# A change to a kernel

A Trainium2 kernel in Tile for eight cores. Each change is traced through the code before it is run; then its result is given, and at the end why.

## The inputs

From the reference program:

~~~python
D_MODEL = 2048
BATCH = 1
SEQ = 512
DEPTH = 1
N_MIXERS = 3
EPS = 1e-6
GLA_HEADS = 4
GLA_DK = D_MODEL // 2
GLA_DV = D_MODEL
GLA_HK = GLA_DK // GLA_HEADS
GLA_HV = GLA_DV // GLA_HEADS
GLA_RANK = 16
GLA_TAU = 16.0
GLA_CHUNK = 64
GLA_IN = 2 * GLA_DK + 2 * GLA_DV + GLA_RANK
POOL_WINDOWS = (2, 4, 8, 16)
POOL_GROUPS = 4
POOL_GW = D_MODEL // POOL_GROUPS
DIFF_HEADS = 8
DIFF_HD = D_MODEL // DIFF_HEADS // 2
DIFF_VD = 2 * DIFF_HD
Q_BLOCK = 128
REL_BUCKETS = 32
REL_MAX_DIST = 128
FFN_HIDDEN = ((8 * D_MODEL + 3 * 256 - 1) // (3 * 256)) * 256
N_GLA = (DEPTH + 2) // N_MIXERS
N_POOL = (DEPTH + 1) // N_MIXERS
N_DIFF = DEPTH // N_MIXERS
kernel_name = "hybrid_gla_pool_diffattn_trunk"
_drawn_inputs = setup_float32
def setup_float32(seed: int = 0) -> dict:
    key = jax.random.key(0)
    ks = jax.random.split(key, 20)
    D = D_MODEL
    nrm = jax.random.normal
    out_scale = (2 * DEPTH) ** -0.5
    return {
        "x": nrm(ks[0], (BATCH, SEQ, D), jnp.float32),
        "norm_g": 1.0 + 0.02 * nrm(ks[1], (DEPTH, 2, D), jnp.float32),
        "gla_w_in": nrm(ks[2], (N_GLA, D, GLA_IN), jnp.float32) * D ** -0.5,
        "gla_w_a2": nrm(ks[3], (N_GLA, GLA_RANK, GLA_DK), jnp.float32) * GLA_RANK ** -0.5,
        "gla_b_a": 0.1 * nrm(ks[4], (N_GLA, GLA_DK), jnp.float32),
        "gla_g_norm": 1.0 + 0.02 * nrm(ks[5], (N_GLA, GLA_HV), jnp.float32),
        "gla_w_out": nrm(ks[6], (N_GLA, GLA_DV, D), jnp.float32) * GLA_DV ** -0.5 * out_scale,
        "pool_w": nrm(ks[7], (N_POOL, POOL_GROUPS, POOL_GW, POOL_GW), jnp.float32) * POOL_GW ** -0.5,
        "pool_scale": 1.0 + 0.1 * nrm(ks[8], (N_POOL, D), jnp.float32),
        "diff_w_in": nrm(ks[9], (N_DIFF, D, 3 * D), jnp.float32) * D ** -0.5,
        "diff_q_gain": 1.0 + 0.02 * nrm(ks[10], (N_DIFF, DIFF_HD), jnp.float32),
        "diff_k_gain": 1.0 + 0.02 * nrm(ks[11], (N_DIFF, DIFF_HD), jnp.float32),
        "diff_lambda": 0.1 * nrm(ks[12], (N_DIFF, 4, DIFF_HD), jnp.float32),
        "diff_sub_gain": 1.0 + 0.02 * nrm(ks[13], (N_DIFF, DIFF_VD), jnp.float32),
        "diff_w_out": nrm(ks[14], (N_DIFF, D, D), jnp.float32) * D ** -0.5 * out_scale,
        "rel_bias": 0.5 * nrm(ks[15], (REL_BUCKETS, 2 * DIFF_HEADS), jnp.float32),
        "ffn_w_gu": nrm(ks[16], (DEPTH, D, 2 * FFN_HIDDEN), jnp.float32) * D ** -0.5,
        "ffn_w_down": nrm(ks[17], (DEPTH, FFN_HIDDEN, D), jnp.float32) * FFN_HIDDEN ** -0.5 * out_scale,
    }
def setup_float32(seed=0):
    import zlib
    import numpy as np
    out = dict(_drawn_inputs(seed))
    spreads = {}
    factors = {'norm_g': 2.774, 'gla_b_a': 3.188, 'gla_g_norm': 6.643}
    for name, (base, spread) in spreads.items():
        noise = np.random.default_rng([zlib.crc32(name.encode()), seed]).standard_normal(out[name].shape)
        drawn = base * np.exp(spread * noise) if base else spread * noise
        out[name] = __import__('jax').numpy.asarray(drawn.astype(out[name].dtype))
    for name, factor in factors.items():
        out[name] = (out[name] * factor).astype(out[name].dtype)
    return out
def setup_inputs():
    return {k: jnp.asarray(v).astype(jnp.bfloat16) for k, v in setup_float32(0).items()}
~~~

## The kernel

This version passes the check below.

~~~python
import numpy as np
import concourse.bass as bass
from concourse import mybir
from concourse.replica_groups import get_hbm_peer
BF = mybir.dt.bfloat16
F32 = mybir.dt.float32
U8 = mybir.dt.uint8
ACT = mybir.ActivationFunctionType
ALU = mybir.AluOpType
ENG = mybir.EngineType
GROUPS = [list(range(8))]
EPS = 1e-6
D = 2048
KT = 16
FH = 5632
LEVELS = (128, 64, 32, 16)
REP = "R p f -> S p R f"
def input_shard_spec():
    return {
        "x": (None, "hbm", None),
    }
def _masks():
    s = np.arange(128)[:, None]
    t = np.arange(128)[None, :]
    m = np.zeros((128, 4, 128), np.uint8)
    for i, c in enumerate((64, 32, 16)):
        m[:, i, :] = (s // (2 * c) == t // (2 * c)) & (s % (2 * c) < c) & (t % (2 * c) >= c)
    m[:, 3, :] = (s // 16 == t // 16) & (s <= t)
    return m
def kernel(tc, ins, outs):
    nc = tc.nc
    x = ins["x"][0]
    w_in = ins["gla_w_in"][0]
    out = outs[0][0]
    perm = tc.sbuf_pool(name="perm", bufs=1)
    psum = tc.psum_pool(name="psum", bufs=1)
    order = tc.manual_schedule()
    with perm as pp, psum as ps, order:
        def mm(shape=(128, 512), dt=F32, name="mm"):
            return ps.tile(list(shape), dt, name=name, tag="mm", bufs=6)
        def sm(shape, dt, name):
            return ps.tile(shape, dt, name=name, tag="sm", bufs=2)
        recent = []
        def load(out_, in_, depth=None):
            d = nc.sync.dma_start(out=out_, in_=in_)
            if depth is not None and len(recent) >= depth:
                after(d, recent[-depth])
            recent.append(d)
            return d
        def after(a, b):
            tc.add_manual_dep(a.ins, b.ins.name,
                              mybir.DependencyInfo(mybir.DependencyClass.Sync, mybir.DependencyReason.DATA),
                              reason="dma order")
        with tc.sbuf_pool(name="ph1", bufs=1) as p1:
            xn = [p1.tile([128, 1024], BF, name=f"xn{j}", tag="kb2", bufs=4) for j in range(4)]
            rows = p1.tile([16, 128], BF, name="rows")
            def xload(j):
                c, i = divmod(j, 2)
                eng = nc.scalar if j == 2 else nc.sync
                eng.dma_start(out=xn[j][:], in_=x[i * 128:(i + 1) * 128, c * 1024:(c + 1) * 1024])
            xload(0)
            xload(1)
            identf = pp.tile([128, 128], F32, name="identf")
            identb = pp.tile([128, 128], BF, name="identb")
            onesf = pp.tile([128, 256], F32, name="onesf")
            nc.scalar.dma_start(out=rows[0:16, :], in_=ins["norm_g"][0, 0, :].rearrange("(k p) -> k p", p=128))
            nc.gpsimd.memset(onesf[:, 0:128], 1.0)
            nc.gpsimd.affine_select(out=identf[:], in_=onesf[:, 0:128], pattern=[[-1, 128]], compare_op=ALU.is_equal,
                                    fill=0.0, base=0, channel_multiplier=1)
            xload(2)
            warm = pp.tile([128, 512], BF, name="warm")
            nc.vector.memset(warm[:], 0.0)
            nc.vector.tensor_copy(identb[:], identf[:])
            pid = nc.sync.partition_id()
            h = nc.sync.snap(pid // 2)
            pidg = nc.gpsimd.partition_id()
            half = nc.gpsimd.snap(pidg % 2)
            peer = nc.gpsimd.snap((pidg + 1) % 2 + (pidg // 2) * 2)
            onesb = pp.tile([128, 128], BF, name="onesb")
            mhalf = pp.tile([128, 2], F32, name="mhalf")
            masks = pp.tile([128, 4, 128], U8, name="masks")
            cols = pp.tile([128, 16], F32, name="cols")
            colp = pp.tile([128, 8], F32, name="colp")
            wo = pp.tile([128, KT, 256], BF, name="wo")
            gua = pp.tile([128, KT, 2, 384], BF, name="gua")
            xr = pp.tile([128, 2, 512], BF, name="xr")
            x1h = pp.tile([128, 2, 2, 256], BF, name="x1h")
            oT = [[pp.tile([128, 8, 256], BF, name=f"oT{i}{c}") for c in range(2)] for i in range(2)]
            h2 = [[pp.tile([128, 8, 256], BF, name=f"h2_{i}{b}") for b in range(2)] for i in range(2)]
            sg = [pp.tile([128, 8, 2], F32, name=f"sg{i}") for i in range(2)]
            xT = p1.tile([128, KT, 256], BF, name="xT")
            wk = p1.tile([128, KT, 256], BF, name="wk")
            wq = p1.tile([128, KT, 256], BF, name="wq")
            wv = p1.tile([128, KT, 512], BF, name="wv")
            wr = p1.tile([128, KT, 512], BF, name="wr")
            wa = p1.tile([128, KT, 16], BF, name="wa")
            wa2 = p1.tile([16, 256], BF, name="wa2")
            rowp = p1.tile([8, 128], BF, name="rowp")
            xs = p1.tile([128, 512], BF, name="xs")
            S_rx = p1.tile([128, 1024], BF, name="S_rx")
            shared = [S_rx[:], xr[:]] + [t[:] for g in oT for t in g] + [t[:] for g in h2 for t in g] + [t[:] for t in sg]
            entry = tc.collective(replica_groups=GROUPS, shared_outs=shared, sems=8)
            cc = entry.__enter__()
            mkt = nc.inline_tensor(_masks(), name="c_masks")
            wiv = w_in.rearrange("(k p) c -> p k c", p=128)
            def wload(dst, base, n, parts):
                s = KT // parts
                for j in range(parts):
                    load(dst[:, j * s:(j + 1) * s, :], wiv[:, j * s:(j + 1) * s, bass.ds(base, n)])
            for q in range(4):
                load(wk[:, 4 * q:4 * q + 4, :], wiv[:, 4 * q:4 * q + 4, bass.ds(h * 256 + 1024, 256)])
                if q == 0:
                    xload(3)
            load(wa[:], wiv[:, :, 6144:6160])
            for b in range(2):
                nc.sync.dma_start(out=rowp[b:b + 1, :], in_=ins["norm_g"][0, 1:2, bass.ds(b * 1024 + pid * 128, 128)])
            nc.sync.dma_start(out=rowp[2:4, :], in_=ins["gla_b_a"][0, bass.ds(h * 256, 256)].rearrange("(k p) -> k p", p=128))
            nc.sync.dma_start(out=rowp[4:8, :], in_=ins["gla_g_norm"][0, :].rearrange("(k p) -> k p", p=128))
            nc.sync.dma_start(out=wa2[:], in_=ins["gla_w_a2"][0, :, bass.ds(h * 256, 256)])
            wload(wv, h * 512 + 2048, 512, 8)
            wload(wq, h * 256, 256, 2)
            for c in range(2):
                for j in range(2):
                    load(wr[:, 8 * j:8 * j + 8, c * 256:(c + 1) * 256],
                         wiv[:, 8 * j:8 * j + 8, bass.ds(h * 512 + 4096 + c * 256, 256)])
                if c == 0:
                    nc.sync.dma_start(out=masks[:], in_=mkt[:, :, :])
            wov = ins["gla_w_out"][0].rearrange("(k p) c -> p k c", p=128)
            guv = ins["ffn_w_gu"][0].rearrange("(k p) c -> p k c", p=128)
            def guload(dst, c0, n, js=range(4), first=None, gs=(0, 1)):
                for j in js:
                    for g in gs:
                        ks = slice(4 * j, 4 * j + 4)
                        d = load(dst[:, ks, g, :], guv[:, ks, bass.ds(pid * 704 + g * FH + c0, n)], 3)
                        if first is not None:
                            after(d, first)
                            first = None
            def load_rest(first):
                for j in range(2):
                    for b in range(2):
                        d = load(wo[:, 8 * j:8 * j + 8, b * 128:(b + 1) * 128],
                             wov[:, 8 * j:8 * j + 8, bass.ds(b * 1024 + pid * 128, 128)], 2)
                        if j == 0 and b == 1:
                            after(d, first)
                guload(gua, 0, 384, range(2))
                guload(gua, 0, 384, (2,), gs=(0,))
            nc.vector.memset(onesb[:], 1.0)
            nc.gpsimd.memset(onesf[:, 128:256], 1.0)
            nc.gpsimd.memset(mhalf[:], -0.5)
            c01 = p1.tile([128, 2], F32, name="c01")
            nc.gpsimd.memset(c01[:, 0:1], 0.0)
            nc.gpsimd.memset(c01[:, 1:2], 1.0)
            m01 = p1.tile([128, 1], F32, name="m01")
            nc.gpsimd.tensor_copy(m01[:], c01[:, bass.ds(half, 1)])
            scT = [p1.tile([128, 128], BF, name=f"scT{i}") for i in range(2)]
            for i in range(2):
                nc.gpsimd.memset(scT[i][:], 0.0)
            pw = mm(name="pw")
            for _ in range(5):
                nc.tensor.matmul(pw[:], warm[:, 0:128], warm[:], start=True, stop=True)
            E = p1.tile([128, 8, 512], BF, name="E")
            ssq = p1.tile([128, 4], F32, name="ssq")
            rstd = p1.tile([128, 2], F32, name="rstd")
            def square(j):
                nc.scalar.activation(E[:, 2 * j:2 * j + 2, :].rearrange("p a b -> p (a b)"), xn[j][:], ACT.Square,
                                     scale=D ** -0.5, accum_out=ssq[:, j:j + 1])
            def flip(j):
                c, i = divmod(j, 2)
                pt = [mm((128, n, 128), BF, "pt") for n in (5, 3)]
                for k in range(8):
                    nc.tensor.transpose(pt[k // 5][:, k % 5, :], xn[j][:, k * 128:(k + 1) * 128], identb[:])
                nc.vector.tensor_tensor(xT[:, 8 * c:8 * c + 5, i * 128:(i + 1) * 128], pt[0][:],
                                        cols[:, 8 * c:8 * c + 5].unsqueeze(2).to_broadcast([128, 5, 128]), ALU.mult)
                for k in range(5, 8):
                    nc.scalar.activation(xT[:, 8 * c + k, i * 128:(i + 1) * 128], pt[1][:, k - 5, :], ACT.Copy,
                                         scale=cols[:, 8 * c + k:8 * c + k + 1])
            def key(j, k0):
                for k in range(k0, k0 + 4):
                    nc.tensor.matmul(pk[j][:], wk[:, k, j * 128:(j + 1) * 128], xT[:, k, :],
                                     start=(k == 0), stop=(k == KT - 1))
            pc = sm([128, 16], BF, "pc")
            nc.tensor.transpose(pc[:], rows[:], identb[0:16, 0:16])
            nc.vector.tensor_copy(cols[:, 0:16], pc[:])
            square(0)
            flip(0)
            flip(1)
            flip(2)
            pk = [mm((128, 256), F32, "pk") for _ in range(2)]
            key(0, 0)
            key(1, 0)
            flip(3)
            square(1)
            square(2)
            nc.vector.scalar_tensor_tensor(E[:, 6:8, :].rearrange("p a b -> p (a b)"), xn[3][:], 1.0 / D, xn[3][:],
                                           ALU.mult, ALU.mult, accum_out=ssq[:, 3:4])
            for q in range(1, 4):
                for j in range(2):
                    key(j, 4 * q)
            nc.vector.tensor_tensor(rstd[:], ssq[:, 0:2], ssq[:, 2:4], ALU.add)
            nc.vector.tensor_scalar(rstd[:], rstd[:], EPS, None, ALU.add)
            nc.gpsimd.tensor_tensor(rstd[:], rstd[:], mhalf[:, 0:2], ALU.pow)
            for b in range(2):
                for i in range(2):
                    at = i * 256 + b * 128
                    nc.gpsimd.tensor_copy(xs[:, at:at + 128], xn[2 * b + i][:, bass.ds(peer * 128, 128)])
                    nc.gpsimd.tensor_copy(xr[:, bass.ds(half, 1), at:at + 128].rearrange("p o c -> p (o c)"),
                                          xn[2 * b + i][:, bass.ds(pidg * 128, 128)])
            dg = p1.tile([128, 2, 2, 128], BF, name="dg")
            rbc = p1.tile([128, 256], F32, name="rbc")
            pa = sm([128, 2, 16], F32, "pa")
            for i in range(2):
                for k in range(KT):
                    nc.tensor.matmul(pa[:, i, :], xT[:, k, i * 128:(i + 1) * 128], wa[:, k, :],
                                     start=(k == 0), stop=(k == KT - 1))
            alt = p1.tile([128, 2, 16], BF, name="alt")
            for i in range(2):
                nc.vector.tensor_scalar(alt[:, i, :], pa[:, i, :], rstd[:, i:i + 1], None, ALU.mult)
            def jit(t):
                return t.rearrange("p (i j t) -> p j i t", i=2, j=2)
            def role(t, c, u):
                return t.rearrange("p (J u c) -> p J u c", u=2, c=c)[:, :, u, :]
            kb = p1.tile([128, 512], BF, name="kb")
            qb = p1.tile([128, 512], BF, name="qb")
            vb = p1.tile([128, 2, 512], BF, name="vb", tag="kb2", bufs=4)
            QK = [p1.tile([128, 512], BF, name=f"QK{li}") for li in range(4)]
            Qd = p1.tile([128, 512], BF, name="Qd")
            Kd = p1.tile([128, 512], BF, name="Kd")
            qin = p1.tile([128, 512], BF, name="qin")
            kdec = p1.tile([128, 512], BF, name="kdec")
            pz = [sm([128, 256], F32, "pz") for _ in range(2)]
            za = p1.tile([128, 2, 256], F32, name="za")
            t1 = p1.tile([128, 2, 256], F32, name="t1")
            bS = p1.tile([128, 2, 256], F32, name="bS")
            blast = p1.tile([128, 2], F32, name="blast")
            bflat = bS[:].rearrange("p j t -> p (j t)")
            def value(i, k0, k1):
                for k in range(k0, k1):
                    nc.tensor.matmul(pv[i][:], xT[:, k, i * 128:(i + 1) * 128], wv[:, k, :],
                                     start=(k == 0), stop=(k == KT - 1))
            def value_out(i):
                nc.scalar.activation(vb[:, i, :], pv[i][:], ACT.Copy, scale=rstd[:, i:i + 1])
            pv = [mm(name="pv") for _ in range(2)]
            value(0, 0, 2)
            value(1, 0, 2)
            pal = sm([16, 256], BF, "pal")
            for i in range(2):
                nc.tensor.transpose(pal[:, i * 128:(i + 1) * 128], alt[:, i, :], identb[:])
            alr = p1.tile([16, 256], BF, name="alr")
            nc.vector.tensor_copy(alr[:], pal[:])
            pc2 = sm([128, 8], BF, "pc2")
            nc.tensor.transpose(pc2[:], rowp[:], identb[0:8, 0:8])
            nc.vector.tensor_copy(colp[:], pc2[:])
            value(0, 2, 4)
            for j in range(2):
                nc.tensor.matmul(pz[j][:], wa2[:, j * 128:(j + 1) * 128], alr[:], start=True, stop=True)
            for j in range(2):
                nc.vector.tensor_scalar(t1[:, 1 - j, :], pz[1 - j][:], colp[:, 3 - j:4 - j], 0.0, ALU.add, ALU.min)
                nc.scalar.activation(za[:, j, :], pz[j][:], ACT.Abs, bias=colp[:, 2 + j:3 + j])
            nc.scalar.activation(za[:], za[:], ACT.Exp, scale=-1.0)
            nc.scalar.activation(za[:], za[:], ACT.Ln, bias=1.0)
            dum = p1.tile([128, 1], F32, name="dum")
            nc.scalar.activation(dum[:], onesf[:, 0:1], ACT.Exp)
            for i in range(2):
                nc.vector.tensor_scalar(dg[:, 0, i, :], identf[:], rstd[:, i:i + 1], None, ALU.mult)
                nc.vector.scalar_tensor_tensor(dg[:, 1, i, :], identf[:], rstd[:, i:i + 1], dg[:, 0, i, :],
                                               ALU.mult, ALU.subtract)
            value(1, 2, 4)
            for k in (4, 6):
                value(0, k, k + 2)
                value(1, k, k + 2)
            prb = mm((128, 256), F32, "prb")
            for e in range(2):
                nc.tensor.matmul(prb[:], onesb[:], dg[:, e, :, :], start=(e == 0), stop=(e == 1))
            nc.vector.tensor_copy(rbc[:], prb[:])
            nc.vector.scalar_tensor_tensor(t1[:], t1[:], -160.0, za[:], ALU.max, ALU.subtract)
            for j in range(2):
                nc.vector.tensor_tensor_scan(bS[:, j, :], onesf[:], t1[:, j, :], 0.0, ALU.mult, ALU.add)
            nc.vector.tensor_scalar(blast[:], bS[:, :, 255], 1.0 / 16, None, ALU.mult)
            for j in range(2):
                nc.vector.tensor_tensor(jit(kb[:])[:, j, :, :], pk[j][:].rearrange("p (i t) -> p i t", i=2),
                                        rbc[:].rearrange("p (i t) -> p i t", i=2), ALU.mult)
            for k in range(8, KT, 2):
                value(0, k, k + 2)
                value(1, k, k + 2)
            def fac(n, src, scale):
                nc.scalar.activation(jit(E[:, n, :]), src.rearrange("p (j i t) -> p j i t", j=2, i=2), ACT.Exp, scale=scale)
            for j in range(2):
                nc.scalar.activation(jit(E[:, 7, :])[:, j, :, :], bS[:, j, :].rearrange("p (i t) -> p i t", i=2), ACT.Exp,
                                     scale=-1.0 / 16, bias=blast[:, j:j + 1])
            nc.vector.tensor_tensor(kdec[:], kb[:], E[:, 7, :], ALU.mult)
            dl = p1.tile([128, 512], F32, name="dl", tag="dl", bufs=3)
            bv = bflat.rearrange("p (J c) -> p J c", c=16)
            nc.vector.tensor_tensor(dl[:].rearrange("p (J c) -> p J c", c=16), bv,
                                    bv[:, :, 7:8].to_broadcast([128, 32, 16]), ALU.subtract)
            value_out(0)
            value_out(1)
            fac(4, dl[:], 1.0 / 16)
            fac(5, dl[:], -1.0 / 16)
            def level(li, pool=True):
                c = LEVELS[li]
                dl = p1.tile([128, 512], F32, name="dl", tag="dl", bufs=3)
                bv = bflat.rearrange("p (J u c) -> p J u c", u=2, c=c)
                dv = dl[:].rearrange("p (J u c) -> p J u c", u=2, c=c)
                nJ = 256 // c
                ref = bv[:, :, 0, c - 1:c].to_broadcast([128, nJ, c])
                nc.vector.tensor_tensor(dv[:, :, 0, :], ref, bv[:, :, 0, :], ALU.subtract)
                nc.vector.tensor_tensor(dv[:, :, 1, :], bv[:, :, 1, :], ref, ALU.subtract)
                fac(li, dl[:], 1.0 / 16)
                if pool:
                    key_role(li)
            def key_role(li):
                c = LEVELS[li]
                if li:
                    nc.gpsimd.tensor_tensor(role(QK[li][:], c, 0), role(kb[:], c, 0), role(E[:, li, :], c, 0), ALU.mult)
                else:
                    nc.gpsimd.tensor_tensor(QK[0][:, 0:256], kb[:, 0:256], E[:, 0, 0:256], ALU.mult)
            def query(i, hooks=()):
                pq = mm((128, 2, 128), F32, "pq")
                for j in range(2):
                    for k in range(KT):
                        nc.tensor.matmul(pq[:, j, :], wq[:, k, j * 128:(j + 1) * 128], xT[:, k, i * 128:(i + 1) * 128],
                                         start=(k == 0), stop=(k == KT - 1))
                        for hj, hk, fn in hooks:
                            if (hj, hk) == (j, k):
                                fn()
                return pq
            def query_ev(i, pq):
                sl = slice(i * 256, (i + 1) * 256)
                nc.vector.scalar_tensor_tensor(
                    qb[:, sl].rearrange("p (j t) -> p j t", j=2), pq[:], 1.0 / 16,
                    rbc[:, i * 128:(i + 1) * 128].unsqueeze(1).to_broadcast([128, 2, 128]), ALU.mult, ALU.mult)
                nc.vector.tensor_tensor(Qd[:, sl], qb[:, sl], E[:, 4, sl], ALU.mult)
                for li in (3, 2, 1):
                    c = LEVELS[li]
                    nc.vector.tensor_tensor(role(QK[li][:, sl], c, 1), role(qb[:, sl], c, 1),
                                            role(E[:, li, sl], c, 1), ALU.mult)
            def query_in(i):
                sl = slice(i * 256, (i + 1) * 256)
                if i == 1:
                    nc.vector.tensor_tensor(QK[0][:, sl], qb[:, sl], E[:, 0, sl], ALU.mult)
                nc.vector.tensor_tensor(qin[:, sl], qb[:, sl], E[:, 6, sl], ALU.mult)
            rg = [p1.tile([128, 512], BF, name=f"rg{i}") for i in range(2)]
            def gate(i, v0, v1, hooks=()):
                n = v1 - v0
                pr = mm((128, n, 128), F32, "pr")
                for v in range(v0, v1):
                    for k in range(KT):
                        nc.tensor.matmul(pr[:, v - v0, :], wr[:, k, v * 128:(v + 1) * 128], xT[:, k, i * 128:(i + 1) * 128],
                                         start=(k == 0), stop=(k == KT - 1))
                        for hv, hk, fn in hooks:
                            if (hv, hk) == (v, k):
                                fn()
                rt = p1.tile([128, 512], F32, name="rt", tag="rt", bufs=2)
                nc.vector.tensor_tensor(rt[:, 0:n * 128].rearrange("p (v t) -> p v t", v=n), pr[:],
                                        rbc[:, i * 128:(i + 1) * 128].unsqueeze(1).to_broadcast([128, n, 128]), ALU.mult)
                nc.scalar.activation(rg[i][:, v0 * 128:v1 * 128], rt[:, 0:n * 128], ACT.Silu)
            def scores(i):
                pS = sm([128, 4, 128], F32, "psc")
                for li in range(4):
                    for j in range(2):
                        sl = slice(i * 256 + j * 128, i * 256 + (j + 1) * 128)
                        L, R = (QK[li + 1], QK[li + 1]) if li < 3 else (Kd, Qd)
                        nc.tensor.matmul(pS[:, li, :], L[:, sl], R[:, sl], start=(j == 0), stop=(j == 1))
                nc.vector.tensor_copy(scT[i][0:64, 64:128], pS[0:64, 0, 64:128])
                for li in range(1, 4):
                    nc.vector.copy_predicated(scT[i][:], masks[:, li, :], pS[:, li, :])
            scX = p1.tile([128, 128], BF, name="scX")
            def cross_mm():
                pX = mm((128, 128), F32, "pX")
                for j in range(2):
                    nc.tensor.matmul(pX[:], QK[0][:, j * 128:(j + 1) * 128], QK[0][:, 256 + j * 128:256 + (j + 1) * 128],
                                     start=(j == 0), stop=(j == 1))
                return pX
            def cross_ev(pX):
                nc.scalar.copy(scX[:], pX[:])
            S_in = p1.tile([128, 1024], BF, name="S_in", tag="kb2", bufs=4)
            def mix(i):
                po = mm((128, 4, 128), F32, "po")
                for v in range(4):
                    vs = slice(v * 128, (v + 1) * 128)
                    nc.tensor.matmul(po[:, v, :], vb[:, i, vs], scT[i][:], start=True, stop=False)
                    if i == 1:
                        nc.tensor.matmul(po[:, v, :], vb[:, 0, vs], scX[:], start=False, stop=False)
                    for j in range(2):
                        nc.tensor.matmul(po[:, v, :], S_in[:, j * 512 + v * 128:j * 512 + (v + 1) * 128],
                                         qin[:, i * 256 + j * 128:i * 256 + (j + 1) * 128], start=False, stop=(j == 1))
                sq = p1.tile([128, 512], BF, name="sq", tag="sq", bufs=2)
                nc.scalar.activation(sq[:], po[:].rearrange("p v t -> p (v t)"), ACT.Square, scale=512 ** -0.5)
                return po, sq
            rso = p1.tile([128, 2], F32, name="rso")
            pbc = [None, None]
            def norm(i, sq):
                pn = sm([128, 1], F32, "pn")
                for v in range(4):
                    nc.tensor.matmul(pn[:], sq[:, v * 128:(v + 1) * 128], onesb[:, 0:1], start=(v == 0), stop=(v == 3))
                nc.vector.tensor_scalar(rso[:, i:i + 1], pn[:], EPS, None, ALU.add)
                nc.gpsimd.tensor_tensor(rso[:, i:i + 1], rso[:, i:i + 1], mhalf[:, 0:1], ALU.pow)
            def spread(i):
                dg3 = p1.tile([128, 2, 128], BF, name="dg3", tag="dg3", bufs=2)
                nc.vector.tensor_scalar(dg3[:, 0, :], identf[:], rso[:, i:i + 1], None, ALU.mult)
                nc.vector.scalar_tensor_tensor(dg3[:, 1, :], identf[:], rso[:, i:i + 1], dg3[:, 0, :], ALU.mult, ALU.subtract)
                return dg3
            def spread_mm(i, dg3):
                pbc[i] = sm([128, 128], F32, "pbc")
                for e in range(2):
                    nc.tensor.matmul(pbc[i][:], onesb[:], dg3[:, e, :], start=(e == 0), stop=(e == 1))
            S_own = p1.tile([128, 1024], BF, name="S_own", tag="kb2", bufs=4)
            pay1 = p1.tile([128, 1024], BF, name="pay1", tag="kb2", bufs=4)
            payA, payB = pay1[:, 0:512], pay1[:, 512:1024]
            kdT = p1.tile([128, 2, 2, 128], BF, name="kdT")
            pSs = []
            def flip_keys():
                pkt = sm([128, 2, 2, 128], BF, "pkt")
                for i in range(2):
                    for j in range(2):
                        nc.tensor.transpose(pkt[:, i, j, :], kdec[:, i * 256 + j * 128:i * 256 + (j + 1) * 128], identb[:])
                nc.vector.tensor_copy(kdT[:], pkt[:])
            def own_state():
                for j in range(2):
                    pS = mm(name="pS")
                    for i in range(2):
                        nc.tensor.matmul(pS[:], kdT[:, i, j, :], vb[:, i, :], start=(i == 0), stop=(i == 1))
                    pSs.append(pS)
            pq0 = query(0, ((0, 3, flip_keys), (1, 3, own_state)))
            level(3)
            nc.scalar.copy(S_own[:, 0:512], pSs[0][:])
            level(2, False)
            nc.vector.tensor_tensor(Kd[:], kb[:], E[:, 5, :], ALU.mult)
            level(1, False)
            last = nc.vector.tensor_copy(S_own[:, 512:1024], pSs[1][:])
            load_rest(last)
            for arm in tc.SwitchCoreId([ENG.Pool], n=128):
                nbr = get_hbm_peer(arm.pa)
                to = dict(pid=nbr.peer_pid, routing_id=nbr.peer_routing_id, dma_engine_mask=nbr.peer_dma_mask)
                cc.remote_dma(S_rx[:], S_own[:], remote_sem=cc.sems[0], **to)
                cc.remote_dma(xr[:, arm.logical % 2, :], xs[:], remote_sem=cc.sems[0], **to)
            cc.wait_inc(cc.sems[0], 32, acquire=[xr[:], S_rx[:]])
            key_role(2)
            key_role(1)
            fac(6, bflat, 1.0 / 16)
            query_ev(0, pq0)
            level(0)
            query_in(0)
            if True:
                pend = {}
                def send(dst, src, sem, done=True):
                    n = cc.remote_dma_broadcast_einops(dst, src, remote_sem=cc.sems[sem], repeat=REP)
                    tot, outs_ = pend.get(sem, (0, []))
                    pend[sem] = (tot + n, outs_ + [dst])
                    if done:
                        cc.wait_inc(cc.sems[sem], pend[sem][0], acquire=pend[sem][1])
                gate(0, 0, 2)
                scores(0)
                nc.vector.tensor_scalar(S_in[:], S_rx[:], m01[:, 0:1], None, ALU.mult)
                pq1 = query(1)
                poA, sqA = mix(0)
                tt = [p1.tile([128, 512], BF, name=f"tt{i}") for i in range(2)]
                pay = (payA, payB)
                po = [poA, None]
                query_ev(1, pq1)
                query_in(1)
                def part(i, c):
                    cs = slice(c * 256, (c + 1) * 256)
                    nc.vector.tensor_tensor(tt[i][:, cs], po[i][:, 2 * c:2 * c + 2, :].rearrange("p v t -> p (v t)"),
                                            rg[i][:, cs], ALU.mult)
                def sendo(i, c):
                    cs = slice(c * 256, (c + 1) * 256)
                    d = nc.vector.tensor_tensor(pay[i][:, cs].rearrange("p (v t) -> p v t", v=2),
                                            tt[i][:, cs].rearrange("p (v t) -> p v t", v=2),
                                            pbc[i][:].unsqueeze(1).to_broadcast([128, 2, 128]), ALU.mult)
                    send(oT[i][c][:], pay[i][:, cs], 7 if (i, c) == (0, 1) else 1 + i + c)
                    return d
                def donorm(i, sq):
                    norm(i, sq)
                    part(i, 0)
                dgA, dgB = [], []
                gate(0, 2, 4, [(2, 12, lambda: donorm(0, sqA)), (3, 15, lambda: dgA.append(spread(0)))])
                pX = cross_mm()
                spread_mm(0, dgA[0])
                sendo(0, 0)
                part(0, 1)
                sendo(0, 1)
                cross_ev(pX)
                scores(1)
                gate(1, 0, 2)
                pyA, pyB = ([mm((128, 256), F32, "py") for _ in range(2)] for _ in range(2))
                def resid(py, i):
                    for b in range(2):
                        for u in range(2):
                            nc.tensor.matmul(py[b][:, u * 128:(u + 1) * 128],
                                             xr[:, u, i * 256 + b * 128:i * 256 + (b + 1) * 128], identb[:],
                                             start=(u == 0), stop=False)
                resid(pyA, 0)
                resid(pyB, 1)
                po[1], sqB = mix(1)
                for v in range(4):
                    wv4 = wo[:].rearrange("p (h v) c -> p h v c", v=4)[:, :, v, :]
                    nc.vector.tensor_scalar(wv4, wv4, colp[:, 4 + v:5 + v], None, ALU.mult)
                gate(1, 2, 4, [(2, 12, lambda: donorm(1, sqB)), (3, 15, lambda: dgB.append(spread(1)))])
                def outk(py, i, ks, blk, last):
                    for n, k in enumerate(ks):
                        hh, v = divmod(k, 4)
                        rhs = oT[i][v // 2][:, 2 * hh:2 * hh + 2, (v % 2) * 128:(v % 2 + 1) * 128]
                        nc.tensor.matmul(py[blk][:], wo[:, k, blk * 128:(blk + 1) * 128], rhs,
                                         start=False, stop=(last and n == len(ks) - 1))
                pay2 = [pp.tile([128, 2, 256], BF, name=f"pay2_{i}") for i in range(2)]
                spay = [pp.tile([128, 2], F32, name=f"spay{i}") for i in range(2)]
                sq2 = [pp.tile([128, 2, 256], BF, name=f"sq2_{i}") for i in range(2)]
                def finish_blk(py, i, b):
                    d = nc.scalar.activation(pay2[i][:, b, :], py[b][:], ACT.Copy, scale=colp[:, b:b + 1])
                    send(h2[i][b][:], pay2[i][:, b, :], 6 if i else 4 + b, done=(i, b) == (0, 0))
                    nc.scalar.activation(sq2[i][:, b, :], py[b][:], ACT.Square, scale=D ** -0.5)
                    nc.vector.tensor_copy(x1h[:, b, i, :], py[b][:])
                    return d
                def ssq2(i):
                    pq2 = sm([128, 2], F32, "pq2")
                    for u in range(2):
                        for b in range(2):
                            nc.tensor.matmul(pq2[:, u:u + 1], sq2[i][:, b, u * 128:(u + 1) * 128], onesb[:, 0:1],
                                             start=(b == 0), stop=(b == 1))
                    nc.vector.tensor_copy(spay[i][:], pq2[:])
                    send(sg[i][:], spay[i][:], 5 + i)
                allk = list(range(KT))
                k1 = [k for k in allk if k % 4 < 2]
                k2 = [k for k in allk if k % 4 >= 2]
                outk(pyA, 0, k1[:4], 0, False)
                spread_mm(1, dgB[0])
                sendo(1, 0)
                part(1, 1)
                sendo(1, 1)
                outk(pyA, 0, k1[4:], 0, False)
                outk(pyA, 0, k2, 0, True)
                guload(gua, 0, 384, (2,), finish_blk(pyA, 0, 0), gs=(1,))
                outk(pyA, 0, k1 + k2, 1, True)
                guload(gua, 0, 384, (3,), finish_blk(pyA, 0, 1))
                k1 = [k for k in allk if k % 4 < 2]
                k2 = [k for k in allk if k % 4 >= 2]
                outk(pyB, 1, k1, 0, False)
                ssq2(0)
                outk(pyB, 1, k1, 1, False)
                outk(pyB, 1, k2, 0, True)
                finish_blk(pyB, 1, 0)
                outk(pyB, 1, k2, 1, True)
                wlast = finish_blk(pyB, 1, 1)
                rb = []
                dg2 = [pp.tile([128, 2, 2, 128], BF, name=f"dg2_{i}") for i in range(2)]
                def stat2(i):
                    st = pp.tile([128, 2], F32, name=f"st{i}")
                    nc.vector.tensor_reduce(st[:], sg[i][:].rearrange("p r u -> p u r"), axis=mybir.AxisListType.X, op=ALU.add)
                    nc.vector.tensor_scalar(st[:], st[:], EPS, None, ALU.add)
                    nc.gpsimd.tensor_tensor(st[:], st[:], mhalf[:, 0:2], ALU.pow)
                    for u in range(2):
                        nc.vector.tensor_scalar(dg2[i][:, 0, u, :], identf[:], st[:, u:u + 1], None, ALU.mult)
                        nc.vector.scalar_tensor_tensor(dg2[i][:, 1, u, :], identf[:], st[:, u:u + 1], dg2[i][:, 0, u, :],
                                                       ALU.mult, ALU.subtract)
                def rms2(i):
                    prb = sm([128, 256], F32, "prb2")
                    for e in range(2):
                        nc.tensor.matmul(prb[:], onesb[:], dg2[i][:, e, :, :], start=(e == 0), stop=(e == 1))
                    r2 = pp.tile([128, 256], F32, name=f"r2_{i}")
                    nc.scalar.copy(r2[:], prb[:])
                    rb.append(r2)
                def proj2(i, ws, hook=None):
                    pg = [mm(name="pg") for _ in ws]
                    for par in range(2):
                        for n, w in enumerate(ws):
                            for r in range(8):
                                nc.tensor.matmul(pg[n][:, 0:256], w(8 * par + r), h2[i][par][:, r, :],
                                                 start=(par == 0 and r == 0), stop=(par == 1 and r == 7))
                            if hook and par == 0 and n == len(ws) - 1:
                                hook()
                    return pg
                def wsel(m, g):
                    if m < 3:
                        return lambda k: gua[:, k, g, m * 128:(m + 1) * 128]
                    if m < 5:
                        return lambda k: gub[:, k, g, (m - 3) * 128:(m - 2) * 128]
                    return lambda k: gut[:, k, :]
                first = proj2(0, [wsel(0, 0), wsel(0, 1), wsel(1, 0), wsel(1, 1)], lambda: ssq2(1))
                stat2(0)
                rms2(0)
            entry.__exit__(None, None, None)
        with tc.sbuf_pool(name="ph2", bufs=1, reuse_waits="tile") as p2:
            wd = p2.tile([128, 44, 256], BF, name="wd")
            gub = p2.tile([128, KT, 2, 320], BF, name="gub")
            gut = p2.tile([128, KT, 128], BF, name="gut")
            GRP = ((0, 1), (2, 3), (4,))
            actg = [[p2.tile([128, 8, 256 * len(g)], BF, name=f"ag{i}_{gi}") for gi, g in enumerate(GRP)] for i in range(2)]
            tailg = [p2.tile([128, 8, 256], BF, name=f"tg{i}") for i in range(2)]
            ogat = [p2.tile([128, 2, 8, 128], BF, name=f"og{T}") for T in range(4)]
            wdv = ins["ffn_w_down"][0]
            guload(gub, 384, 320, range(4), wlast)
            tr = wdv.rearrange("(r q) c -> q r c", r=8)
            for b in range(2):
                cb = slice(b * 128, (b + 1) * 128)
                wb = bass.ds(b * 1024 + pid * 128, 128)
                for r in range(8):
                    load(wd[:, r * 5:(r + 1) * 5, cb], wdv[r * 704:r * 704 + 640, wb].rearrange("(k p) c -> p k c", p=128), 4)
                for g in range(2):
                    load(wd[64 * g:64 * g + 64, 40:44, cb], tr[640:704, 4 * g:4 * g + 4, wb], 4)
            shared = [t[:] for g in actg for t in g] + [t[0:64, :, :] for t in tailg] + [t[:] for t in ogat]
            with tc.collective(replica_groups=GROUPS, shared_outs=shared, sems=8) as cc:
                pend.clear()
                def glu(i, dst, g, u, n):
                    g1 = p2.tile([128, 256], F32, name="g1", tag="g1", bufs=2)
                    s1 = p2.tile([128, 256], F32, name="s1", tag="s1", bufs=2)
                    s2 = p2.tile([128, 256], F32, name="s2", tag="s2", bufs=2)
                    nc.vector.tensor_tensor(g1[0:n, :], g, rb[i][0:n, :], ALU.mult)
                    nc.scalar.activation(s1[0:n, :], g1[0:n, :], ACT.Silu)
                    nc.vector.tensor_tensor(s2[0:n, :], s1[0:n, :], rb[i][0:n, :], ALU.mult)
                    nc.vector.tensor_tensor(dst, u, s2[0:n, :], ALU.mult)
                for i in range(2):
                    for gi, g in enumerate(GRP):
                        ap = p2.tile([128, 512], BF, name="ap", tag="ap", bufs=2)
                        for q, m in enumerate(g):
                            if i == 0 and m < 2:
                                pg, pu = first[2 * m:2 * m + 2]
                            else:
                                pg, pu = proj2(i, [wsel(m, 0), wsel(m, 1)])
                            glu(i, ap[:, q * 256:(q + 1) * 256], pg[:, 0:256], pu[:, 0:256], 128)
                            if i == 0 and m == 3:
                                for gg in range(2):
                                    nc.vector.tensor_copy(gut[:, :, gg * 64:(gg + 1) * 64], gub[:, :, gg, 256:320])
                            if i == 0 and m == 2:
                                stat2(1)
                            if i == 0 and m == 3:
                                rms2(1)
                        send(actg[i][gi][:], ap[:, 0:256 * len(g)], i, done=False)
                    (pm,) = proj2(i, [wsel(5, 0)])
                    ut = p2.tile([64, 256], F32, name="ut", tag="ut", bufs=2)
                    nc.scalar.copy(ut[:], pm[64:128, 0:256])
                    tl = p2.tile([64, 256], BF, name="tl", tag="tl", bufs=2)
                    glu(i, tl[:], pm[0:64, 0:256], ut[:], 64)
                    send(tailg[i][0:64, :, :], tl[:], i)
                    nc.sync.dma_start(out=tailg[i][64:128, 0:4, :], in_=tailg[i][0:64, 4:8, :])
                def store(T, b):
                    bs = slice(0, 2) if b is None else slice(b, b + 1)
                    nc.sync.dma_start(out=out[T * 128:T * 128 + 128, bs.start * 1024:bs.stop * 1024],
                                      in_=ogat[T][:, bs, :, :].rearrange("p b r c -> p (b r c)"))
                for T in (0, 2, 1, 3):
                    hf, i = divmod(T, 2)
                    for b in range(2):
                        c0 = b * 128
                        py = mm((128, 128), F32, "pd")
                        nc.tensor.matmul(py[:], x1h[:, b, i, hf * 128:(hf + 1) * 128], identb[:], start=True, stop=False)
                        for gi, g in enumerate(GRP):
                            for qq, m in enumerate(g):
                                for r in range(8):
                                    nc.tensor.matmul(py[:], actg[i][gi][:, r, qq * 256 + hf * 128:qq * 256 + (hf + 1) * 128],
                                                     wd[:, r * 5 + m, c0:c0 + 128], start=False, stop=False)
                        for c in range(4):
                            nc.tensor.matmul(py[:], tailg[i][:, c, hf * 128:(hf + 1) * 128], wd[:, 40 + c, c0:c0 + 128],
                                             start=False, stop=(c == 3))
                        ob = p2.tile([128, 128], BF, name="ob", tag="ob", bufs=4)
                        nc.vector.tensor_copy(ob[:], py[:])
                        send(ogat[T][:, b, :, :], ob[:], 2 if T % 2 == 0 else 3 + b + T - 1, done=(T, b) not in ((0, 0), (0, 1), (2, 0)))
                        if (T, b) == (2, 1):
                            store(0, None)
                            store(2, None)
                        elif T % 2:
                            store(T, b)
~~~

## The check

Each version is built for the chip and then run in the instruction-level simulator with its race detector on. The run must end, and the outputs must be finite and agree with the reference within bounds. A version can fail by a data race, a semaphore race, a deadlock, NaN or inf, wrong values, a read of memory that it has not written, or a refusal by the build. The simulator fills memory that was never written with NaN and refuses most reads of bytes that still belong to an earlier tile. Tile gives a tile its slot at its first write; tiles of one tag take their slots in the order in which the code first writes them, while other ready work may be reordered; a deadlock over slots is found when the kernel is built.

## Change 1, to the kernel above

~~~diff
--- before.py
+++ after.py
@@ -147,11 +147,6 @@
             nc.vector.memset(onesb[:], 1.0)
             nc.gpsimd.memset(onesf[:, 128:256], 1.0)
             nc.gpsimd.memset(mhalf[:], -0.5)
-            c01 = p1.tile([128, 2], F32, name="c01")
-            nc.gpsimd.memset(c01[:, 0:1], 0.0)
-            nc.gpsimd.memset(c01[:, 1:2], 1.0)
-            m01 = p1.tile([128, 1], F32, name="m01")
-            nc.gpsimd.tensor_copy(m01[:], c01[:, bass.ds(half, 1)])
             scT = [p1.tile([128, 128], BF, name=f"scT{i}") for i in range(2)]
             for i in range(2):
                 nc.gpsimd.memset(scT[i][:], 0.0)
@@ -373,17 +368,18 @@
                 return pX
             def cross_ev(pX):
                 nc.scalar.copy(scX[:], pX[:])
-            S_in = p1.tile([128, 1024], BF, name="S_in", tag="kb2", bufs=4)
             def mix(i):
                 po = mm((128, 4, 128), F32, "po")
-                for v in range(4):
-                    vs = slice(v * 128, (v + 1) * 128)
-                    nc.tensor.matmul(po[:, v, :], vb[:, i, vs], scT[i][:], start=True, stop=False)
-                    if i == 1:
-                        nc.tensor.matmul(po[:, v, :], vb[:, 0, vs], scX[:], start=False, stop=False)
-                    for j in range(2):
-                        nc.tensor.matmul(po[:, v, :], S_in[:, j * 512 + v * 128:j * 512 + (v + 1) * 128],
-                                         qin[:, i * 256 + j * 128:i * 256 + (j + 1) * 128], start=False, stop=(j == 1))
+                for arm in tc.SwitchCoreId([ENG.PE], n=128):
+                    carry = arm.logical % 2 == 1
+                    for v in range(4):
+                        vs = slice(v * 128, (v + 1) * 128)
+                        nc.tensor.matmul(po[:, v, :], vb[:, i, vs], scT[i][:], start=True, stop=(i == 0 and not carry))
+                        if i == 1:
+                            nc.tensor.matmul(po[:, v, :], vb[:, 0, vs], scX[:], start=False, stop=not carry)
+                        for j in range(2 if carry else 0):
+                            nc.tensor.matmul(po[:, v, :], S_rx[:, j * 512 + v * 128:j * 512 + (v + 1) * 128],
+                                             qin[:, i * 256 + j * 128:i * 256 + (j + 1) * 128], start=False, stop=(j == 1))
                 sq = p1.tile([128, 512], BF, name="sq", tag="sq", bufs=2)
                 nc.scalar.activation(sq[:], po[:].rearrange("p v t -> p (v t)"), ACT.Square, scale=512 ** -0.5)
                 return po, sq
@@ -416,11 +412,12 @@
                         nc.tensor.transpose(pkt[:, i, j, :], kdec[:, i * 256 + j * 128:i * 256 + (j + 1) * 128], identb[:])
                 nc.vector.tensor_copy(kdT[:], pkt[:])
             def own_state():
-                for j in range(2):
-                    pS = mm(name="pS")
-                    for i in range(2):
-                        nc.tensor.matmul(pS[:], kdT[:, i, j, :], vb[:, i, :], start=(i == 0), stop=(i == 1))
-                    pSs.append(pS)
+                pSs.extend(mm(name="pS") for _ in range(2))
+                for arm in tc.SwitchCoreId([ENG.PE], n=128):
+                    if arm.logical % 2 == 0:
+                        for j in range(2):
+                            for i in range(2):
+                                nc.tensor.matmul(pSs[j][:], kdT[:, i, j, :], vb[:, i, :], start=(i == 0), stop=(i == 1))
             pq0 = query(0, ((0, 3, flip_keys), (1, 3, own_state)))
             level(3)
             nc.scalar.copy(S_own[:, 0:512], pSs[0][:])
@@ -450,9 +447,7 @@
                     if done:
                         cc.wait_inc(cc.sems[sem], pend[sem][0], acquire=pend[sem][1])
                 gate(0, 0, 2)
-                scores(0)
-                nc.vector.tensor_scalar(S_in[:], S_rx[:], m01[:, 0:1], None, ALU.mult)
-                pq1 = query(1)
+                pq1 = query(1, ((0, 15, lambda: scores(0)),))
                 poA, sqA = mix(0)
                 tt = [p1.tile([128, 512], BF, name=f"tt{i}") for i in range(2)]
                 pay = (payA, payB)
~~~

### Trace

1. Hunks, in order.
 - Hunk 1 drops `c01`, `m01` and their four Pool instructions.
 - Hunk 2 drops `S_in` (tag `kb2`, bufs 4). `mix` now emits its matmuls inside `tc.SwitchCoreId([ENG.PE], n=128)`, and odd cores read `S_rx` directly.
 - Hunk 3 creates both `pS` tiles (tag `mm`, bufs 6) up front and runs their matmuls only in arms with `arm.logical % 2 == 0`.
 - Hunk 4 moves `scores(0)` into `query(1)` as a hook at (0, 15) and drops the multiply that wrote `S_in`.

2. Hunk 1. Is a removed name still needed? `m01` fed only `nc.vector.tensor_scalar(S_in[:], S_rx[:], m01[:, 0:1], ...)`, which hunk 4 drops, and `c01` fed only `m01`. `half` stays in use at `xr[:, bass.ds(half, 1), at:at + 128]`. Nothing dangles, and no semaphore was touched by hand here.

3. Tag `kb2`. The first writes used to be `xn0..xn3`, `vb`, `S_own`, `S_in`, `pay1`: eight tiles on four slots of 2048 bytes. Now they are seven: `vb`, `S_own` and `pay1` take slots given up by `xn` tiles. The readers of `xn` (squares, transposes, and the Pool copies into `xs` and `xr`) come before all three and depend on none of them. Live tiles number at most four, so no cycle over slots arises.

4. `mix` on odd cores, `carry` True. For v = 0, `po[:, 0, :]` gets `vb·scT` with `start=True, stop=False`; with i = 1 it then gets `scX` with `stop=False`; then j = 0 and j = 1 from `S_rx`, with stop at j = 1. v = 3 repeats this on columns 384 to 511. `S_rx` is [128, 1024] BF, so j = 1, v = 3 reads columns 896:1024, within range, and the operands are BF in SBUF as before.

5. `mix` on even cores. i = 0: one matmul with `start=True, stop=True`. i = 1: the second has `stop=True`, and `range(0)` gives no carry term. The old `S_in` was `S_rx` times 0 on even cores, so the sum is unchanged. Does the later `start=True` at v = 1 hurt v = 0? The Trainium skill's PSUM page says `first_mm` clears bits over the bank but not data, and group v = 0 is already complete, so its values stay. Every arm writes all four column blocks of `po`, so the Square afterwards reads 512 written columns on every core.

6. Who writes `S_rx` before PE reads it? The HBM peer's remote DMA, closed by `cc.wait_inc(cc.sems[0], 32, acquire=[xr[:], S_rx[:]])`, which precedes `mix(0)`. The acquire makes the tile written for Tile, whatever engine reads it. On even cores nothing reads `S_rx` any more.

7. Hunk 4: can `scores(0)` between the two halves of `query(1)` form a cycle? Its inputs are `QK[1..3]`, `Kd` and `Qd` for half 0, made by `key_role` calls, `level(3)`, `Kd` and `query_ev(0, pq0)`, all emitted earlier and none dependent on `pq1`. Its PSUM is `psc`, tag `sm`, a different bank from `pq`. At the hook group j = 0 of `pq` has just closed, and j = 1 opens afterwards in its own columns. `scT[0]` is ready before `mix(0)`. This closes.

8. Hunk 3, even cores. `pSs[0]` and `pSs[1]` each get i = 0 with start and i = 1 with stop, all 512 fp32 columns, one full 2048-byte bank. `kdT` comes from `flip_keys` at hook (0, 3), ahead of hook (1, 3). Same values as before.

9. Hunk 3, odd cores. The arm body is empty, so no instruction on cores 1, 3, 5, 7 writes `pSs[0]` or `pSs[1]`. Are the readers gated likewise? `nc.scalar.copy(S_own[:, 0:512], pSs[0][:])` and `last = nc.vector.tensor_copy(S_own[:, 512:1024], pSs[1][:])` stand outside any switch, so all eight cores execute them. Both read 512 fp32 columns on 128 partitions.

10. What lies in those banks on an odd core? `mm` allocations by first write: `pw` (1), `pt` pairs (2-7), `pk` (8, 9), the last `pt` pair (10, 11), `pv` (12, 13), `prb` (14), `pq0` (15), `pS` (16, 17). With six slots, each `pS` lands in a bank used by an earlier tile, such as a `pk` or `prb` (1024 bytes written) or a `pv` (2048 bytes). The bytes therefore still belong to that earlier tile, or in a bank whose earlier tiles were all shorter, partly were never written and hold NaN. No slot choice gives an odd core `pS` data of its own.

11. Does a later line make that harmless? An odd core's `S_own` goes to its even peer's `S_rx`, which step 5 shows is unused, so the final numbers would survive. That protects the outputs only. The read itself still occurs on the odd core, well before any output, and the check refuses a read of unwritten bytes or of an earlier tile's bytes. `load_rest(last)` also hangs on the second such copy, so neither copy can be skipped.

12. Could another fault come first? Tile sees the writes of the even arms, so the build has a first write for a slot; whether the builder objects to a tile first written inside a switch arm, as with `po` and `pS`, no printed line shows. NaN travelling through `S_own` would follow only after the offending read. No race is seen, since reader and earlier users of the slot stay ordered by Tile.

13. Forecast: the ungated copies of `pSs[0]` and `pSs[1]` on the odd cores read PSUM that no instruction of those cores wrote for that tile. This is certain on every schedule, so the run should stop there with a read of unwritten or stale bytes. A NaN report is the nearest alternative.

Verdict before the run: it reads memory that it has not written, or goes out of bounds (chance of passing: 6 in 100).

### Result

The version read memory that it had not written, or went out of bounds.

~~~text
concourse.bass_interp.WorkerFailure: Worker process crashed during simulation: 2 (exit code 1), 4 (exit code 1), 6 (exit code 1), 8 (exit code 1)
Worker 2 raised RuntimeError: Attempt to read data for psum tensor pS_472 (id: 23) accessed memory that's potentially conflicting with
- pt_256 (line 40, id: 11)
- prb_403 (line 40, id: 20)
~~~

## Trying a fix

Steps 9 and 10 found this fault: `pS_472` is the `pS` tile that the odd arms never write, and `pt_256` and `prb_403` are the tiles named in conflict over its memory. Odd arms need one full write per tile, since ungated copies and the send read it.

~~~diff
--- before.py
+++ after.py
@@ -419,4 +419,7 @@
                             for i in range(2):
                                 nc.tensor.matmul(pSs[j][:], kdT[:, i, j, :], vb[:, i, :], start=(i == 0), stop=(i == 1))
+                    else:
+                        for j in range(2):
+                            nc.tensor.matmul(pSs[j][:], warm[:, 0:128], warm[:], start=True, stop=True)
             pq0 = query(0, ((0, 3, flip_keys), (1, 3, own_state)))
             level(3)
~~~

Each odd arm now writes 128 partitions by 512 columns of both `pS` tiles with zeros from `warm`, so both copies and the send of `S_own` read defined bytes. The even peer never reads that `S_rx`, and even arms keep their state. No tile, slot or semaphore count is added. The remaining risk is a fault further on, in the switch of `mix` or its reads of `S_rx`, which the odd cores never reached. Chance of passing: 86 in 100.

The patched version passed the check.

The run confirms that a full write of both `pS` tiles on odd cores ends the refused read. The patched version was not run on a chip. The patch cures the fault. It gives up a part of the change: odd arms run two zero matmuls instead of none. The first try's "the send read it" is wrong: the send reads `S_own`, not `pS`. Gating both copies might also do, if `S_own` still got defined bytes and `load_rest` an instruction to hang on.

## Why change 1 failed

The deciding rule is the check's: no read of bytes that still belong to an earlier tile. Before the change `own_state` ran its matmuls on every core, so each `pS` was fully written before the copies.

A chip would not be harmed by the read: the Trainium skill's PSUM page says data persists, so stale numbers would be copied and sent to the even peer's `S_rx`, which `mix` there never reads. This is read from the code, not run.

The trace in hindsight. The decisive steps are 9 and 10. Step 1 miscounts: "their four Pool instructions" is three, two memsets and one `tensor_copy`. Recounted, step 10's `mm` order holds, with the first `pS` sixteenth; of the candidates that it gave as examples the message bears out `prb`, and it adds a `pt`. Step 11 rightly held that the outputs would survive, but its "so neither copy can be skipped" does not follow: `load_rest(last)` hangs on the second copy alone, and it could hang on another instruction. The patched version keeps both copies, so the point did not arise. The result settles step 12's doubt whether the builder objects to a tile first written inside an arm: the build went through to simulation.

To carry over. When a producer is moved into a per-core switch arm, list every reader of its tile and check that each either is gated by the same test or finds the bytes that it reads written on the other cores too, in their arms or outside the switch, even where the value it yields is later unused.
